# A change to a kernel

A Trainium2 kernel in raw Bass. Each change is traced through the code before it is run; then its result is given, and at the end why.

## The inputs

From the reference program:

~~~python
D_MODEL = 1024
BATCH = 1
SEQ = 256
DEPTH = 1
PLE_DIM = 256
MOBA_HEADS = 8
MOBA_HEAD_DIM = D_MODEL // 16
MOBA_WIDTH = MOBA_HEADS * MOBA_HEAD_DIM
MOBA_BLOCK = 256
MOBA_TOPK = 3
MOBA_Q_CHUNK = 64
RET_HEADS = 4
RET_HEAD_DIM = D_MODEL // 8
RET_WIDTH = RET_HEADS * RET_HEAD_DIM
RET_CHUNK = 256
MIX_WIDTH = MOBA_WIDTH + RET_WIDTH
IN_PROJ_WIDTH = 3 * MOBA_WIDTH + 4 * RET_WIDTH
SEQ_PAD_MULTIPLE = 256
D_FF = 2816
CONV_WIDTH = 3
RMS_EPS = 1e-6
GN_EPS = 1e-5
CHUNK = 64
EPS = 1e-6
ROPE_THETA = 10000.0
A_HEADS = 8
A_DK = 64
A_DV = 64
CONV_K = 4
B_HEADS = 8
B_KV_HEADS = 2
B_HD = 64
IDX_HEADS = 8
IDX_HD = 64
TOPK_MAX = 256
N_GROUPS = 4
EXPERTS_PER_GROUP = 4
N_EXPERTS = N_GROUPS * EXPERTS_PER_GROUP
TOPK_IN_GROUP = 2
D_EXPERT = 256
A_QK_W = A_HEADS * A_DK
A_V_W = A_HEADS * A_DV
B_Q_W = B_HEADS * B_HD
B_KV_W = B_KV_HEADS * B_HD
CONV_W = 2 * A_QK_W + A_V_W
D_IN = sum(n for _, n in IN_SPLITS)
_drawn_inputs = setup_inputs
def setup_inputs(seed=0):
    out = dict(first_inputs(seed))
    for name, value in second_inputs(seed + 1).items():
        if name != "x":
            out[name + "_2"] = value
    return out
def setup_inputs(seed=0):
    import zlib
    import numpy as np
    out = dict(_drawn_inputs(seed))
    spreads = {}
    factors = {'ret_norm': 3.156,
     'conv_b': 2.995,
     'ple_norm': 20.898,
     'b_gate_2': 8.0,
     'a_norm_g_2': 13.444,
     'b_router_group_2': 40.295,
     'b_router_expert_2': 20.314,
     'final_norm_g_2': 8.005,
     'norm2_g_2': 3.646}
    for name, (base, spread) in spreads.items():
        noise = np.random.default_rng([zlib.crc32(name.encode()), seed]).standard_normal(out[name].shape)
        drawn = base * np.exp(spread * noise) if base else spread * noise
        out[name] = jnp.asarray(drawn.astype(out[name].dtype))
    for name, factor in factors.items():
        out[name] = (out[name] * factor).astype(out[name].dtype)
    return out
~~~

## The kernel

This version passes the check below. Parts that the changes do not touch are left out, as marked.

~~~python
from contextlib import ExitStack
import numpy as np
import concourse.bass as bass
from concourse import mybir
from concourse.alu_op_type import AluOpType as ALU
F32 = mybir.dt.float32
F32R = mybir.dt.float32r
I32 = mybir.dt.int32
ACT = mybir.ActivationFunctionType
AX_X = mybir.AxisListType.X
P = 128
S = 256
NT = S // P
D = 1024
KD = D // P
HD = 64
HEADS = 8
RET_HEADS = 4
# ... lines 19 to 24 left out
QUARTER = 1024
RING = 6
LEAD = 4
RMS_EPS = 1e-6
# ... lines 29 to 35 left out
B_FFN = 9
FFN_STEPS = FFN_TILES // 4
# ... lines 38 to 49 stand in the diff
N_BLOCKS = B_MOE + 3
N_QUARTERS = 4 * N_BLOCKS
# ... lines 52 to 72 left out
def feature_block(w):
    return [w[:, f * P:(f + 1) * P].reshape(-1, P, P).transpose(1, 0, 2).reshape(P, -1) for f in range(w.shape[1] // P)]
def token_block(w):
    return [w[2 * q * P:(2 * q + 2) * P].reshape(2, P, -1).transpose(1, 0, 2).reshape(P, -1) for q in range(4)]
def row_block(w):
    return [w[q * P:(q + 1) * P] for q in range(w.shape[0] // P)]
def weight_stream(a):
    w1, w2 = a["w_in"][0], a["w_in_2"][0]
    moba, ret, qs = HEADS * HD, RET_HEADS * P, []
# ... lines 82 to 91 left out
    up, gate, down = feature_block(a["w_up"][0]), feature_block(a["w_gate"][0]), row_block(a["w_down"][0])
# ... lines 93 to 97 left out
    ple = row_block(a["w_ple"][0])
    qs += up[f:] + gate[f:] + ple[:1] + down[f:] + ple[1:]
    for i in range(2):
        qs += token_block(a["w_ple_gate"][0][:, i * 512:(i + 1) * 512])
    col = {}
    at = 0
    for name, n in (("a_q", 512), ("a_k", 512), ("a_v", 512), ("a_z", 512), ("small", 16), ("b_q", 512), ("b_k", 128),
# ... lines 105 to 116 stand in the diff
    halves = [token_block(a["w_out_2"][0][:, i * 512:(i + 1) * 512]) for i in range(2)]
    qs += [halves[c][f] for c, f in WOUT2_ORDER]
# ... lines 119 to 138 left out
def delta_slots():
    first, second = [("decay", 0), ("begin", 0)], [("decay", 1), ("begin", 1)]
# ... lines 141 to 145 left out
def delta_count(table, slots):
    short = sum(step in slots for step in (("old", 3), ("new", 3)))
    return sum(table[kind] for kind, _ in slots) - (short if table is DELTA_VECTOR else 0)
# ... lines 149 to 155 stand in the diff
        out[name] = slice(at, at + n)
        at += n
# ... lines 158 to 227 left out
def program(nc, weights, smalls, x_in, p_in, vec_in, rows, con_in, slot_in, sel_in, pos_in, out):
    ctx = ExitStack()
    with ctx:
        made = {}
        def sem(name):
            if name not in made:
                made[name] = ctx.enter_context(nc.semaphore(name))
            return made[name]
# ... lines 236 to 241 left out
        h_hi = sb("h_hi", KD * S, F32R)
        h_lo = sb("h_lo", KD * S, F32R)
# ... lines 244 to 249 left out
        h_hi, h_lo, g_hi, g_lo = (x[:, :].rearrange("p (k s) -> p k s", s=S) for x in (h_hi, h_lo, g_hi, g_lo))
        p_hi, p_lo = (x[:, :].rearrange("p (k s) -> p k s", s=S) for x in (p_hi, p_lo))
        x_sb = sb("x_sb", NT * D)
        x3 = x_sb[:, :].rearrange("p (t n) -> p t n", t=NT)
        tok_at = nc.sbuf_base
        tok = sb("tok", NT * D)
        tok3 = tok[:, :].rearrange("p (t n) -> p t n", t=NT)
# ... lines 257 to 259 left out
        stat = sb("stat", 160)
        work_at = nc.sbuf_base
        work = sb("work", ARENA)
        def carve(at, *sizes):
            got = []
            for n in sizes:
                got.append(work[:, at:at + n])
                at += n
            assert at <= ARENA, at
            return got
        roots = stat[:, 64:96].rearrange("p (t n) -> p t n", t=NT)
# ... lines 271 to 276 stand in the diff
        (mq, mk, mv, rq, rk, rv, rg, rg_tanh, bias, ret_s, con1, p_raw, small_raw) = carve(
            1536, 1024, 1024, 1024, 1024, 1024, 1024, 1024, 1024, HEADS * S, 768, CON_N - CON_KEPT, PLE_CHUNKS * S, KD * 44)
        dist, decay = con1[:, 0:S], con1[:, S:]
# ... lines 280 to 290 stand in the diff
        aq, ak, av, gates = (a.rearrange("p (f s) -> p f s", s=S) for a in (aq, ak, av, gates))
        az = az.rearrange("p (t n) -> p t n", t=NT)
        (bq, iq, bk, ik, bv, _, index, masks) = carve(
            ATTENTION, 1024, 1024, 512, S, S, 2048, NT * S, NT * S)
        (ik_bv,) = carve(ATTENTION + 2560, 512)
        bq, iq, bk, ik = (a.rearrange("p (f s) -> p f s", s=S) for a in (bq, iq, bk, ik))
        bv = bv.rearrange("p (t n) -> p t n", t=NT)
        index, masks = (a.rearrange("p (t n) -> p t n", t=NT) for a in (index, masks))
        silu_tanh = carve(ATTENTION + 6144, 1024)[0].rearrange("p (b n) -> p b n", b=2)
        squares = carve(ATTENTION + 3072, 2048)[0].rearrange("p (b n) -> p b n", b=4)
        roots_wide = carve(ATTENTION + 3072, 2048)[0].rearrange("p (t n) -> p t n", t=NT)
# ... lines 302 to 317 left out
        (_, _, _, _, e_act, selectors, comb, comb_t, route, slot_con, slot_route, logit_rows) = carve(0, TILES * D, TILES * D, NT * SLOTS, TILES * S, 1024, DENSE * P, NT * N_EXPERTS, S, 354, SLOT_CON_N,
                          200, S)
# ... lines 320 to 353 left out
        (beta, beta_root, beta_half, decay_g, index_w, soft_a, soft_b) = (
            sb(n, NT * HEADS)[:, :].rearrange("p (t h) -> p t h", t=NT)
            for n in ("beta", "beta_root", "beta_half", "decay_g", "index_w", "soft_a", "soft_b"))
# ... lines 357 to 362 left out
        eps = sb("eps", 3)
        def routes(at, n):
            return route[:, at:at + n].rearrange("p (t n) -> p t n", t=NT)
        logits, keys, first, second, masked = (routes(64 * i, NT * n) for i, n in enumerate((20, 16, 16, 16, 16)))
# ... lines 367 to 379 left out
        def pair(u):
            return bank[2 * (u % 2)], bank[2 * (u % 2) + 1]
# ... lines 382 to 404 left out
                    sp.wait_ge(sem("quarter_done"), 4 * (B_MOE + 2))
# ... lines 406 to 411 left out
                        sp.wait_ge(sem("quarter_done"), N_QUARTERS + freed)
# ... lines 413 to 439 left out
        def _(act_e):
# ... lines 441 to 450 left out
            def hi(q, base=0):
# ... lines 452 to 456 left out
                if not isinstance(n, int) or n >= RING:
                    act_e.wait_ge(sem("quarter_done"), n - (RING - 1))
                nc.scalar.activation(w_hi[:, ring(q)], raw[:, ring(q)], ACT.Copy).then_inc(sem("hi_done"), 1)
            def slot_hi_quarter(i):
# ... lines 461 to 464 left out
                act_e.wait_ge(sem("quarter_done"), n - (RING - 1))
                nc.scalar.activation(w_hi[:, ring(n)], slot_quarter(i), ACT.Copy).then_inc(sem("slot_hi_done"), 1)
# ... lines 467 to 472 stand in the diff
                second_squares.count += 1
                act_e.wait_ge(sem("second_squares"), second_squares.count)
                act_e.wait_ge(sem("first_squares"), second_squares.count)
                nc.scalar.activation(stat[:, 2:4], stat[:, 0:2], ACT.Sqrt, bias=eps[:, 0:1]).then_inc(sem("norm_rooted"), 1)
            second_squares.count = 0
            def norm_hi(n, gain):
                for k in range(KD):
                    act_e.wait_ge(sem("norm_turned"), 4 * n + k // 2 + 1)
                    nc.scalar.activation(h_hi[:, k, :], bank[4 + k // 2][:, (k % 2) * S:(k % 2 + 1) * S], ACT.Copy,
                                         scale=v(gain, k)).then_inc(sem("h_hi_done"), 1)
            def exp(n):
                p = moba_p[:, n % 2 * 384:(n % 2 + 1) * 384]
                for t, part in ((0, p[:, 0:P]), (1, p[:, P:384])):
                    act_e.wait_ge(sem("negated_ready"), 2 * n + t + 1)
                    i = 2 * (n % HEADS) + t
                    nc.scalar.activation(part, part, ACT.Exp, bias=stat[:, 32 + i:33 + i], scale=-1.0,
                                         accum_out=stat[:, 48 + i:49 + i]).then_inc(sem("p_ready"), 1)
            def p_turned_copy(n):
                act_e.wait_ge(sem("p_turned"), n + 1)
                if n >= 2:
                    act_e.wait_ge(sem("head_out"), n - 1)
                nc.scalar.copy(moba_pt[:, n % 2 * 384:(n % 2 + 1) * 384], bank[6 + n % 2][:, 0:384])\
                    .then_inc(sem("pt_ready"), 1)
# ... lines 496 to 522 left out
                act_e.wait_ge(sem("quarter_done"), 4 * B_RG + 4)
# ... lines 524 to 536 left out
            act_e.wait_ge(sem("pair_free0"), 10)
# ... lines 538 to 542 left out
                    act_e.wait_ge(sem("quarter_done"), b + 2)
# ... lines 544 to 572 left out
            for q in range(4 * B_PLE_DOWN, 4 * B_PLE_GATE):
                hi(q + LEAD)
            prepare_root()
# ... lines 576 to 602 stand in the diff
                    act_e.wait_ge(sem("quarter_done"), 4 * b + 4)
                    nc.scalar.copy(dst, pair(u)[i][:, :]).then_inc(sem("unturned_stored"), 1)
# ... lines 605 to 615 stand in the diff
                    nc.scalar.activation(silu_tanh[:, i, :], src[:, 2 * i:2 * i + 2, :], ACT.Tanh, scale=0.5)\
                        .then_inc(sem("silu_tanh_ready"), 1)
# ... lines 618 to 621 left out
            def gate_tanh(i):
                for f in range(4):
                    act_e.wait_ge(sem("quarter_done"), 4 * (B_GATES + i) + 4)
                    k = 4 * i + f
                    ins = nc.scalar.activation(gates[:, k, :], pair(31 + i)[f // 2][:, f % 2 * S:(f % 2 + 1) * S], ACT.Tanh,
                                               scale=0.5, bias=gate_bias[:, k:k + 1])
                    if f % 2:
                        ins.then_inc(sem(f"pair_free{(31 + i) % 2}"), 1)
# ... lines 630 to 667 left out
            def root():
# ... lines 669 to 671 left out
                for i in range(2):
                    of = slice(8 * i, 8 * i + 8)
                    nc.scalar.activation(roots[:, :, of], sums[:, :, of], ACT.Sqrt, scale=(float(HD), 1.0)[i],
                                         bias=root_bias[:, i:i + 1]).then_inc(sem("rooted"), 1)
                act_e.wait_ge(sem("beta_ready"), 1)
                nc.scalar.activation(beta_root[:, :, :], beta[:, :, :], ACT.Sqrt).then_inc(sem("rooted"), 1)
            for q in range(4 * B_IQ, 4 * B_WOUT2):
                tick = q - 4 * B_IQ
                if tick == 2:
                    act_e.wait_ge(sem("constants_loaded"), 16 * N_CONSTANT_LOADS)
                    act_e.wait_ge(sem("soft_in_ready"), 1)
                    nc.scalar.activation(beta[:, :, :], small_tok[:, :, 0:8], ACT.Tanh, scale=0.5)
                    nc.scalar.activation(rate[:, :], row[:, ROW["a_log"]], ACT.Exp)
                    nc.scalar.activation(soft_b[:, :, :], soft_b[:, :, :], ACT.Exp).then_inc(sem("soft_exp"), 1)
# ... lines 686 to 696 stand in the diff
                if tick == 4 * (B_PROJ + 1 - B_IQ):
                    prepare_root()
                    act_e.wait_ge(sem("o_summed"), 1)
                    nc.scalar.activation(stat[:, 96:112], stat[:, 64:80], ACT.Sqrt, scale=1.0 / HD, bias=eps[:, 0:1])\
# ... lines 701 to 735 stand in the diff
            act_e.dma_start(slot_con, slot_in).then_inc(sem("slot_constants_loaded"), 16)
# ... lines 737 to 742 left out
            act_e.wait_ge(sem("pair_free0"), 42)
            second_squares()
            norm_hi(4, "norm2")
            for t in range(NT):
                act_e.wait_ge(sem("x_normed"), 4 * NT + t + 1)
                nc.scalar.activation(tok_hi[t], tok3[:, t, :], ACT.Copy).then_inc(sem("tok_hi_done"), 1)
            first = 4 * B_MOE
# ... lines 750 to 758 left out
                act_e.wait_ge(sem("quarter_done"), first + 4 * i + 2)
# ... lines 760 to 785 left out
                    act_e.wait_ge(sem("quarter_done"), N_QUARTERS + slot_at(s, 5) + 1)
# ... lines 787 to 789 left out
                act_e.wait_ge(sem("quarter_done"), N_QUARTERS + slot_at(s, 3) + 1)
# ... lines 791 to 806 left out
        def _(pe):
            mm = nc.tensor.matmul
            def three(dst, w, h, start, stop, weight_stationary):
                passes = ((0, 0), (0, 1), (1, 0)) if weight_stationary else ((0, 0), (1, 0), (0, 1))
                for n, (i, j) in enumerate(passes):
                    a, b = (w[i], h[j]) if weight_stationary else (h[j], w[i])
                    ins = mm(dst, a, b, start=start and n == 0, stop=stop and n == 2, skip_group_check=True)
                return ins
            def quarter(q):
                return w_hi[:, ring(q)], w_lo[:, ring(q)]
            def await_quarter(n):
                pe.wait_ge(sem("lo_done"), n + 1)
            def await_pair(u):
                if u >= 2:
                    pe.wait_ge(sem(f"pair_free{u % 2}"), 2 * (u // 2))
# ... lines 822 to 830 left out
                        pe.wait_ge(sem("h_lo_done"), KD * norm + k + 1)
                    ins = three(dst, [x[:, k, :] for x in w], [x[:, k, :] for x in h], k == 0, k == KD - 1, True)
                ins.then_inc(sem("quarter_done"), 1)
            def feature_project(b, u, beside=lambda f: None, norm=None, middle=lambda f: None):
                await_pair(u)
                for f in range(4):
                    beside(f)
                    q = 4 * b + f
                    feature_quarter(q, q, pair(u)[f // 2][:, f % 2 * S:(f % 2 + 1) * S], norm=None if f else norm,
                                    middle=lambda: middle(f))
            def token_quarter(q, u, f, h):
                await_quarter(q)
# ... lines 843 to 848 left out
                ins.then_inc(sem("quarter_done"), 1)
            def token_project(b, u, h=(h_hi, h_lo), beside=lambda f: None, norm=None):
                await_pair(u)
                for f in range(4):
                    beside(f)
# ... lines 854 to 859 stand in the diff
                for t in range(NT):
                    for c in range(2):
                        ins = three(banks[2 * t + c][:, :], [x[:, c * 512:(c + 1) * 512] for x in w],
                                    [x[:, k, t * P:(t + 1) * P] for x in h], start, stop, False)
                ins.then_inc(sem("quarter_done"), 1)
            def norm_turn(n):
                for k in range(KD):
                    for t in range(NT):
                        if k == 0:
                            pe.wait_ge(sem("x_normed"), NT * n + t + 1)
                        ins = nc.tensor.transpose(bank[4 + k // 2][:, k % 2 * S + t * P:k % 2 * S + (t + 1) * P],
# ... lines 871 to 876 stand in the diff
                    pe.wait_ge(sem("negated_ready"), 2 * (n - 1))
                for t in range(NT):
                    ins = mm(bank[4 + n % 2][:, t * P:t * P + (t + 1) * P], q3[at:at + HD, f, t * P:(t + 1) * P],
                             k3[at:at + HD, kf(f), 0:(t + 1) * P], start=True, stop=True)
                ins.then_inc(sem("scores_ready"), 1)
            def turn_p(n):
                p = moba_p[:, n % 2 * 384:(n % 2 + 1) * 384]
                pe.wait_ge(sem("p_ready"), 2 * n + 2)
                if n >= 2:
                    pe.wait_ge(sem("head_stored"), 2 * (n - 1))
                for i in range(3):
                    ins = nc.tensor.transpose(bank[6 + n % 2][:, i * P:(i + 1) * P], p[:, i * P:(i + 1) * P], ident)
                ins.then_inc(sem("p_turned"), 1)
            def head_out(n, v3, at):
# ... lines 891 to 896 left out
                    .then_inc(sem("head_out"), 1)
# ... lines 898 to 990 left out
            pe.wait_ge(sem("pair_free0"), n + 10)
# ... lines 992 to 994 left out
            row_quarter(q, q, bank[0:4], (p_hi, p_lo), 0, True, False)
# ... lines 996 to 1005 stand in the diff
                    c = slice(at + k * n, at + (k + 1) * n)
                    ins = three(bank[4][0:n, 0:S], (sm_hi[:, c], sm_lo[:, c]), [x[:, k, :] for x in (h_hi, h_lo)],
                                k == 0, k == KD - 1, True)
                ins.then_inc(sem("small_rows_ready"), 1)
                pe.wait_ge(sem("small_rows_stored"), 1 + (norm == 4))
# ... lines 1011 to 1038 left out
            def kv_project(b, u):
                await_pair(u)
# ... lines 1041 to 1045 left out
                await_quarter(q)
# ... lines 1047 to 1051 left out
                ins.then_inc(sem("quarter_done"), 1)
            def second_beside(tick):
                if tick in (6, 7, 10, 11, 13, 14):
# ... lines 1055 to 1073 stand in the diff
                    mix_turn(4)
                    spread_roots(2)
# ... lines 1076 to 1086 left out
            def spread_roots(i):
                pe.wait_ge(sem("roots_widened"), i // 2 + 1)
# ... lines 1089 to 1102 left out
                pe.wait_ge(sem("g_masked_ready"), 2 * (t + 1))
# ... lines 1104 to 1217 left out
            def beside(block_):
                first = 4 * (block_ - B_IQ)
                return {"beside": lambda f: second_beside(first + f)}
# ... lines 1221 to 1232 stand in the diff
                for f in range(4):
                    q = 4 * (B_PROJ + i) + f
                    second_beside(q - 4 * B_IQ)
# ... lines 1236 to 1239 left out
                    if f % 2 == 0:
                        await_pair(u)
                    if f == 0:
                        pe.wait_ge(sem("mix_lo_done"), 12 + 4 * i)
                    await_quarter(q)
# ... lines 1245 to 1251 left out
                    ins.then_inc(sem("quarter_done"), 1)
# ... lines 1253 to 1327 left out
                        pe.wait_ge(sem("pair_free0"), 44)
# ... lines 1329 to 1336 left out
                ins.then_inc(sem("quarter_done"), 1)
# ... lines 1338 to 1362 left out
                ins.then_inc(sem("quarter_done"), 1)
# ... lines 1364 to 1390 left out
        def _(dve):
            V = nc.vector
            chain = [0]
            def link(ins):
                chain[0] += 1
                ins.then_inc(sem("vector_link"), 1)
                dve.wait_ge(sem("vector_link"), chain[0])
            def rsqrt(y, root, v_):
                link(V.reciprocal(y, root))
                link(V.tensor_tensor(root, y, y, ALU.mult))
                link(V.scalar_tensor_tensor(root, root, -0.5, v_, ALU.mult, ALU.mult))
                link(V.scalar_tensor_tensor(y, root, 1.5, y, ALU.add, ALU.mult))
# ... lines 1403 to 1414 left out
                            .then_inc(sem("x_normed"), 1)
            norm.count = 0
            def norm_lo(n, gain):
                for k in range(KD):
                    dve.wait_ge(sem("h_hi_done"), KD * n + k // 2 * 2 + 2)
                    V.scalar_tensor_tensor(h_lo[:, k, :], bank[4 + k // 2][:, k % 2 * S:(k % 2 + 1) * S], v(gain, k),
                                           h_hi[:, k, :].bitcast(F32), ALU.mult, ALU.subtract)\
                        .then_inc(sem("h_lo_done"), 1)
            def store_pair(b, u, dsts):
                for i, dst in enumerate(dsts):
                    dve.wait_ge(sem("quarter_done"), 4 * b + 4)
# ... lines 1426 to 1437 left out
            def store_head(n, at):
                dve.wait_ge(sem("head_out"), n + 1)
                i = 2 * (n % HEADS)
                link(V.reciprocal(stat[:, 48 + i:50 + i], stat[:, 48 + i:50 + i]))
                for t in range(NT):
                    V.tensor_scalar(tok3[:, t, at:at + HD], bank[6 + n % 2][:, 384 + HD * t:448 + HD * t],
                                    stat[:, 48 + i + t:49 + i + t], None, ALU.mult).then_inc(sem("head_stored"), 1)
# ... lines 1445 to 1515 left out
                    .then_inc(sem("pair_free0"), 1)
# ... lines 1517 to 1538 left out
            dve.wait_ge(sem("pair_free0"), 8)
# ... lines 1540 to 1546 left out
                    dve.wait_ge(sem("quarter_done"), done)
# ... lines 1548 to 1552 left out
            dve.wait_ge(sem("pair_free0"), 10)
# ... lines 1554 to 1558 left out
            def ffn_up(b, i, n_up, f):
# ... lines 1560 to 1571 left out
                dve.wait_ge(sem("quarter_done"), b + 4)
# ... lines 1573 to 1575 left out
                V.tensor_tensor(g_lo[:, 2 * i:2 * i + 2, :], act[:, i, :].rearrange("p (f s) -> p f s", s=S),
                                g_hi[:, 2 * i:2 * i + 2, :].bitcast(F32), ALU.subtract).then_inc(sem("act_lo_done"), 1)
# ... lines 1578 to 1584 left out
            for t in range(NT):
                for c in range(2):
                    dve.wait_ge(sem("quarter_done"), 4 * B_PLE_DOWN + 3)
                    part = x3[:, t, c * 512:(c + 1) * 512]
                    V.tensor_tensor(part, bank[4 + 2 * t + c][:, :], part, ALU.add).then_inc(sem("x_summed"), 1)
            dve.wait_ge(sem("x_summed"), 4)
            norm(2)
            for t in range(NT):
                for c in range(2):
                    dve.wait_ge(sem("quarter_done"), 4 * B_PLE_DOWN + 4)
# ... lines 1595 to 1629 stand in the diff
                return a.unsqueeze(1).broadcast_to([a.shape[0], n, a.shape[1]])
# ... lines 1631 to 1646 left out
            V.tensor_tensor(decay_g, decay_g, each_of(rate[:, :], NT), ALU.mult).then_inc(sem("g_ready"), 1)
            def rope(r):
# ... lines 1649 to 1655 stand in the diff
                V.tensor_tensor(x, plain, each_of(cos, n), ALU.mult).then_inc(sem(f"pair_free{u % 2}"), 1)
                dve.wait_ge(sem("rope_added"), 2 * r + 1)
# ... lines 1658 to 1664 stand in the diff
                        if back > 1:
                            dve.wait_ge(sem("conv2_step"), 8 * n + 4 * (back - 2) + f + 1)
                        c = dst[:, f, back:S]
# ... lines 1668 to 1671 left out
                        elif f % 2:
                            ins.then_inc(sem(f"pair_free{u % 2}"), 1)
            def silu2(n, dst):
                for i in range(2):
                    dve.wait_ge(sem("silu_tanh_ready"), 2 * n + i + 1)
                    x = dst[:, 2 * i:2 * i + 2, :]
                    V.scalar_tensor_tensor(x, silu_tanh[:, i, :].rearrange("p (f s) -> p f s", s=S), 1.0, x,
                                           ALU.add, ALU.mult).then_inc(sem("silu_done"), 1)
# ... lines 1680 to 1726 left out
            index_add(2)
            choose_keys()
# ... lines 1729 to 1756 stand in the diff
                V.tensor_tensor(x, x, bank[4 + i % 2][:, :].rearrange("p (f s) -> p f s", s=S), ALU.mult)\
# ... lines 1758 to 1767 stand in the diff
                    V.tensor_tensor(dst, each_of(con[:, CON[mask]], HEADS), spread(decay_g[:, t, :], CHUNK), ALU.mult)\
                        .then_inc(sem("g_masked_ready"), 1)
# ... lines 1770 to 1778 left out
            def delta_begin(n, t):
                k, val = (b[:, :].rearrange("p (h c) -> p h c", c=HD) for b in (bank[4], bank[5]))
                dve.wait_ge(sem("beta_half_ready"), 1)
# ... lines 1782 to 1870 left out
                dve.wait_ge(sem("quarter_done"), 4 * (B_PROJ + i) + f + 1)
# ... lines 1872 to 1909 left out
            dve.wait_ge(sem("pair_free0"), 42)
# ... lines 1911 to 1938 left out
                dve.wait_ge(sem("norm_turned"), 20)
# ... lines 1940 to 1978 left out
                dve.wait_ge(sem("quarter_done"), 4 * (B_MOE + i) + 4)
# ... lines 1980 to 2042 left out
                    dve.wait_ge(sem("quarter_done"), N_QUARTERS)
# ... lines 2044 to 2100 left out
~~~

## The check

Each version is built for the chip and then run in the instruction-level simulator with its race detector on. The run must end, and the outputs must be finite and agree with the reference within bounds. A version can fail by a data race, a semaphore race, a deadlock, NaN or inf, wrong values, a read of memory that it has not written, or a refusal by the build. The simulator fills memory that was never written with NaN and refuses most reads of bytes that still belong to an earlier tile.

## Change 1, to the kernel above

~~~diff
--- before.py
+++ after.py
@@ -38,12 +38,12 @@
 B_FFN_LAST = B_FFN + 3 * FFN_STEPS
 B_PLE_DOWN = B_FFN_LAST + 1
 B_PLE_GATE = B_PLE_DOWN + 1
-B_IQ = B_PLE_GATE + 2
+B_AZ = B_PLE_GATE + 2
+B_IQ = B_AZ + 1
 B_KV = B_IQ + 1
 B_BQ = B_KV + 1
 B_AQ = B_BQ + 1
-B_AZ = B_AQ + 3
-B_GATES = B_AZ + 1
+B_GATES = B_AQ + 3
 B_PROJ = B_GATES + 4
 B_WOUT2 = B_PROJ + 2
 B_MOE = B_WOUT2 + 2
@@ -105,12 +105,12 @@
                     ("b_v", 128), ("i_q", 512), ("i_k", 64), ("i_w", 8), ("gate_a", D), ("gate_b", D)):
         col[name] = w2[:, at:at + n]
         at += n
-    qs += feature_block(col["i_q"])
+    qs += token_block(col["a_z"]) + feature_block(col["i_q"])
     kv = [col["b_k"][:, :HD], col["b_k"][:, :HD], col["b_k"][:, HD:], col["b_k"][:, HD:], col["i_k"], col["i_k"]]
     qs += feature_block(np.concatenate(kv + [col["b_v"]], axis=1)) + feature_block(col["b_q"])
     for name in ("a_q", "a_k", "a_v"):
         qs += feature_block(col[name])
-    qs += token_block(col["a_z"]) + feature_block(col["gate_a"]) + feature_block(col["gate_b"])
+    qs += feature_block(col["gate_a"]) + feature_block(col["gate_b"])
     for name in ("w_proj_b_2", "w_proj_a_2"):
         tiles = feature_block(a[name][0])
         qs += [np.concatenate(tiles[i:i + 2], axis=1) for i in range(0, 8, 2)]
@@ -149,7 +149,8 @@
 ATTENTION = 1536 + 4096 + 2 * KD * S
 HEAD_TICK = 19
 DELTA_SLOTS = delta_slots()
-DELTA_START = 2 * (HEAD_TICK + 10)
+HEAD_PAIRS = HEADS // 2
+DELTA_START = 2 * (HEAD_TICK + HEAD_PAIRS + 3)
 def columns(*sizes):
     at, out = 0, {}
     for name, n in sizes:
@@ -271,6 +272,8 @@
         agg = stat[:, 112:128].rearrange("p (g s) -> p g s", s=2)
         bank = [ctx.enter_context(nc.psum_tensor(f"bank{i}", [P, 512], F32)) for i in range(8)]
         ident = con[:, CON["ident"]]
+        def tile_bank(t, k):
+            return bank[4 + 2 * t + k // 4][:, k % 4 * P:(k % 4 + 1) * P]
         def v(name, i=0, n=1):
             return vec[:, VEC[name].start + i:VEC[name].start + i + n]
         (moba_p, moba_pt) = carve(0, 768, 768)
@@ -280,11 +283,12 @@
         mq, mk, rq, rk = (a.rearrange("p (f s) -> p f s", s=S) for a in (mq, mk, rq, rk))
         mv, rv, rg, rg_tanh = (a.rearrange("p (t n) -> p t n", t=NT) for a in (mv, rv, rg, rg_tanh))
         bias = bias.rearrange("p (h s) -> p h s", s=S)
-        (conv, act, ple, ple_tanh, norm_row) = carve(1536, 2 * 512, 2 * 512, NT * D, NT * 512, D)
+        (conv, act, ple, _, norm_row) = carve(1536, 2 * 512, 2 * 512, NT * D, NT * 512, D)
         conv = conv.rearrange("p (b f s) -> p b f s", b=2, s=S)
         act = act.rearrange("p (b n) -> p b n", b=2)
         ple3 = ple.rearrange("p (t n) -> p t n", t=NT)
-        ple_tanh = ple_tanh.rearrange("p (t n) -> p t n", t=NT)
+        gain_squares = carve(1536, NT * D)[0].rearrange("p (t n) -> p t n", t=NT)
+        double = stat[:, 32:64].rearrange("p (t n) -> p t n", t=NT)
         cos, sin = carve(ARENA - 512, S, S)
         (angle, turns) = carve(ARENA - 1024, S, S)
         (aq, ak, av, az, gates) = carve(1536, 1024, 1024, 1024, 1024, 2 * KD * S)
@@ -467,6 +471,8 @@
             def prepare_root():
                 act_e.wait_ge(sem("eps_ready"), 1)
                 nc.scalar.activation(eps[:, 2:3], eps[:, 0:1], ACT.Sqrt)
+            def prepare_tanh():
+                nc.scalar.activation(eps[:, 2:3], eps[:, 0:1], ACT.Tanh)
             def second_squares():
                 nc.scalar.activation(tok3[:, 1, :], x3[:, 1, :], ACT.Square, scale=D ** -0.5, accum_out=stat[:, 1:2])\
                     .then_inc(sem("second_squares"), 1)
@@ -576,27 +582,66 @@
             act_e.wait_ge(sem("x_summed"), 4)
             second_squares()
             norm_hi(2, "ple_norm")
-            for q in range(4 * B_PLE_GATE, 4 * B_IQ):
-                hi(q + LEAD)
-            for n in range(2):
-                for t in range(NT):
-                    act_e.wait_ge(sem("quarter_done"), 4 * (B_PLE_GATE + n) + 4)
-                    if n == 1:
-                        act_e.wait_ge(sem("ple_added"), t + 1)
-                    nc.scalar.activation(ple_tanh[:, t, :], pair(22 + n)[t][:, :], ACT.Tanh, scale=0.5)\
-                        .then_inc(sem(f"pair_free{n}"), 1)
+            def norm_hi_tile(n, gain, t, ks):
+                for k in ks:
+                    act_e.wait_ge(sem("norm_turned") if t else sem("first_turned"), k // 4 * 2 + 2 + (4 * n if t else 0))
+                    nc.scalar.activation(h_hi[:, k, t * P:(t + 1) * P], tile_bank(t, k), ACT.Copy,
+                                         scale=v(gain, k)).then_inc(sem("h_hi_done" if t else "first_h_hi"), 1)
+            def ple_tanh(c, t):
+                if c == 0:
+                    act_e.wait_ge(sem("quarter_done"), 4 * B_PLE_GATE + 4)
+                elif t == 0:
+                    act_e.wait_ge(sem("gate_first"), 1)
+                else:
+                    act_e.wait_ge(sem("quarter_done"), 4 * B_PLE_GATE + 8)
+                gate = pair(22 + c)[t][:, :]
+                nc.scalar.activation(gate, gate, ACT.Tanh, scale=0.5).then_inc(sem("ple_tanh_ready"), 1)
+            def plain_squares(c, t):
+                act_e.wait_ge(sem(f"pair_free{c}"), 22 + t + 1)
+                of = slice(c * 512, (c + 1) * 512)
+                nc.scalar.activation(tok3[:, t, of], x3[:, t, of], ACT.Square, scale=D ** -0.5, accum_out=double[:, t, c:c + 1])\
+                    .then_inc(sem("plain_squares"), 1)
+            def gained_squares(c, t):
+                act_e.wait_ge(sem("gained"), NT * c + t + 1)
+                of = slice(c * 512, (c + 1) * 512)
+                nc.scalar.activation(gain_squares[:, t, of], ple3[:, t, of], ACT.Square, scale=D ** -0.5,
+                                     accum_out=double[:, t, 2 + c:3 + c]).then_inc(sem("gained_squares"), 1)
+            def double_root(t):
+                act_e.wait_ge(sem("double_summed"), t + 1)
+                nc.scalar.activation(double[:, t, 8:10], double[:, t, 4:6], ACT.Sqrt).then_inc(sem("double_rooted"), 1)
+            first = 4 * B_PLE_GATE + LEAD
+            for q in range(4):
+                hi(first + q)
+            for t in range(NT):
+                ple_tanh(0, t)
+            for q in range(4, 6):
+                hi(first + q)
+            for t in range(NT):
+                plain_squares(0, t)
+                gained_squares(0, t)
+            ple_tanh(1, 0)
             prepare_root()
-            act_e.wait_ge(sem("ple_added"), 2 * NT)
-            for t in range(NT):
-                nc.scalar.activation(tok3[:, t, :], x3[:, t, :], ACT.Square, scale=D ** -0.5, accum_out=stat[:, 20 + t:21 + t])\
-                    .then_inc(sem("double_squares"), 1)
-            act_e.wait_ge(sem("double_squares"), NT)
-            act_e.wait_ge(sem("gained"), NT)
-            nc.scalar.activation(tok3[:, 1, :], ple3[:, 1, :], ACT.Square, scale=D ** -0.5, accum_out=stat[:, 23:24])\
-                .then_inc(sem("double_squares"), 1)
-            act_e.wait_ge(sem("double_summed"), 1)
-            nc.scalar.activation(stat[:, 16:20], stat[:, 8:12], ACT.Sqrt).then_inc(sem("double_rooted"), 1)
-            norm_hi(3, "norm1")
+            plain_squares(1, 0)
+            gained_squares(1, 0)
+            double_root(0)
+            prepare_tanh()
+            for q in range(6, 8):
+                hi(first + q)
+            ple_tanh(1, 1)
+            norm_hi_tile(3, "norm1", 0, range(4))
+            plain_squares(1, 1)
+            norm_hi_tile(3, "norm1", 0, range(4, KD))
+            prepare_root()
+            gained_squares(1, 1)
+            double_root(1)
+            for q in range(8, 10):
+                hi(first + q)
+            norm_hi_tile(3, "norm1", 1, range(KD))
+            for q in range(10, 12):
+                hi(first + q)
+            for t in range(NT):
+                act_e.wait_ge(sem("quarter_done"), 4 * B_AZ + 4)
+                nc.scalar.activation(tok3[:, t, 512:D], pair(24)[t][:, :], ACT.Tanh, scale=0.5).then_inc(sem("az_tanh_ready"), 1)
             act_e.wait_ge(sem("first_out"), NT)
             def store(b, u, dsts):
                 for i, dst in enumerate(dsts):
@@ -605,11 +650,11 @@
             def conv2_first(n, dst):
                 for f in range(4):
                     act_e.wait_ge(sem("quarter_done"), 4 * (B_AQ + n) + 4)
-                    nc.scalar.activation(dst[:, f, :], pair(27 + n)[f // 2][:, f % 2 * S:(f % 2 + 1) * S], ACT.Copy,
+                    nc.scalar.activation(dst[:, f, :], pair(28 + n)[f // 2][:, f % 2 * S:(f % 2 + 1) * S], ACT.Copy,
                                          scale=v("conv_w2", (4 * n + f) * 4 + 3)).then_inc(sem("conv2_first"), 1)
             def silu2(n, src):
                 for i in range(2):
-                    u = 27 + n
+                    u = 28 + n
                     act_e.wait_ge(sem(f"pair_free{u % 2}"), 2 * (u // 2) + i + 1)
                     if n:
                         act_e.wait_ge(sem("silu_done"), 2 * (n - 1) + i + 1)
@@ -686,11 +731,11 @@
                     act_e.wait_ge(sem("soft_exp"), 1)
                     nc.scalar.activation(soft_b[:, :, :], soft_b[:, :, :], ACT.Ln, bias=1.0).then_inc(sem("soft_ready"), 1)
                 if tick == 4:
-                    store(B_IQ, 24, (iq[:, 0:2, :], iq[:, 2:4, :]))
+                    store(B_IQ, 25, (iq[:, 0:2, :], iq[:, 2:4, :]))
                 if tick == 8:
-                    store(B_KV, 25, (bk[:, :, :], ik_bv))
+                    store(B_KV, 26, (bk[:, :, :], ik_bv))
                 if tick == 12:
-                    store(B_BQ, 26, (bq[:, 0:2, :], bq[:, 2:4, :]))
+                    store(B_BQ, 27, (bq[:, 0:2, :], bq[:, 2:4, :]))
                 if tick in (16, 20, 24):
                     n = (tick - 16) // 4
                     conv2_first(n, (aq, ak, av)[n])
@@ -701,35 +746,33 @@
                         .then_inc(sem("o_rooted"), 1)
                     for k in range(4):
                         mix_hi(k, 12 + k, v("a_norm"))
+                pairs = tick - HEAD_TICK
+                for n in (2 * pairs - 2, 2 * pairs - 1):
+                    if 0 <= n < HEADS:
+                        p_turned_copy(HEADS + n)
+                for n in (2 * pairs, 2 * pairs + 1):
+                    if 0 <= n < HEADS:
+                        exp(HEADS + n)
                 delta_slot(2 * tick, delta_step)
                 hi(q + LEAD)
                 delta_slot(2 * tick + 1, delta_step)
                 if tick in (12, 13, 14):
                     index_relu(tick - 12)
-                if tick in (18, 22, 26):
-                    n = (18, 22, 26).index(tick)
+                if tick in (18, 22, 25):
+                    n = (18, 22, 25).index(tick)
                     silu2(n, (aq, ak, av)[n])
-                if tick == 25:
+                if tick == 23:
                     for i in range(4):
                         act_e.wait_ge(sem("silu_done"), 4)
                         nc.scalar.square(squares[:, i, :], (aq, ak)[i // 2][:, 2 * (i % 2):2 * (i % 2) + 2, :])\
                             .then_inc(sem("squared"), 1)
-                if tick == 28:
-                    for t in range(NT):
-                        act_e.wait_ge(sem("quarter_done"), 4 * B_AZ + 4)
-                        nc.scalar.activation(tok3[:, t, 0:512], pair(30)[t][:, :], ACT.Tanh, scale=0.5)\
-                            .then_inc(sem("az_tanh_ready"), 1)
-                if 1 <= tick - HEAD_TICK <= HEADS:
-                    p_turned_copy(HEADS + tick - HEAD_TICK - 1)
-                if 0 <= tick - HEAD_TICK < HEADS:
-                    exp(HEADS + tick - HEAD_TICK)
-                if tick == HEAD_TICK + HEADS:
+                if tick == HEAD_TICK + HEAD_PAIRS + 1:
                     root()
-                if tick == HEAD_TICK + HEADS + 1:
+                if tick == HEAD_TICK + HEAD_PAIRS + 2:
                     for k in range(4, 8):
                         mix_hi(k, 4 + k)
-                if tick >= 32 and tick % 4 == 0 and tick < 48:
-                    gate_tanh((tick - 32) // 4)
+                if tick >= 28 and tick % 4 == 0 and tick < 44:
+                    gate_tanh((tick - 28) // 4)
                 if q >= 4 * (B_PROJ + 1) + 1:
                     merged_hi(q - 4 * (B_PROJ + 1) - 1)
             merged_hi(3)
@@ -854,6 +897,17 @@
                     if norm is not None:
                         pe.wait_ge(sem("h_lo_done"), KD * norm + 2 * f + 2)
                     token_quarter(4 * b + f, u, f, h)
+            def token_half(q, u, f, t):
+                if t == 0:
+                    await_quarter(q)
+                w = [x.rearrange("p (k c) -> p k c", c=512) for x in quarter(q)]
+                for j in range(2):
+                    k = 2 * f + j
+                    ins = three(pair(u)[t][:, :], [x[:, j, :] for x in w],
+                                [x[:, k, t * P:(t + 1) * P] for x in (h_hi, h_lo)], k == 0, k == KD - 1, False)
+                if t:
+                    ins.then_inc(sem("quarter_done"), 1)
+                return ins
             def row_quarter(n, q, banks, h, k, start, stop):
                 await_quarter(n)
                 w = quarter(q)
@@ -871,6 +925,12 @@
                                                   tok3[:, t, k * P:(k + 1) * P], ident)
                     if k % 2:
                         ins.then_inc(sem("norm_turned"), 1)
+            def norm_turn_tile(n, t):
+                pe.wait_ge(sem("x_normed"), NT * n + t + 1)
+                for k in range(KD):
+                    ins = nc.tensor.transpose(tile_bank(t, k), tok3[:, t, k * P:(k + 1) * P], ident)
+                    if k % 2:
+                        ins.then_inc(sem("norm_turned" if t else "first_turned"), 1)
             def scores(n, q3, k3, kf):
                 f, at = n % HEADS // 2, HD * (n % 2)
                 if n >= 2:
@@ -996,10 +1056,23 @@
             down_block(4 * B_FFN_LAST, 5, n, False, True, 2)
             row_quarter(q + 3, q + 3, bank[0:4], (p_hi, p_lo), 1, False, True)
             norm_turn(2)
-            for i in range(2):
-                token_project(B_PLE_GATE + i, 22 + i, norm=None if i else 2)
+            token_project(B_PLE_GATE, 22, norm=2)
+            await_pair(23)
+            for t in range(NT):
+                for f in range(4):
+                    ins = token_half(4 * (B_PLE_GATE + 1) + f, 23, f, t)
+                if t == 0:
+                    ins.then_inc(sem("gate_first"), 1)
+            norm_turn_tile(3, 0)
+            await_pair(24)
+            for f in range(4):
+                pe.wait_ge(sem("first_h_lo"), 2 * f + 2)
+                token_half(4 * B_AZ + f, 24, f, 0)
+            norm_turn_tile(3, 1)
+            for f in range(4):
+                pe.wait_ge(sem("h_lo_done"), KD * 3 + 2 * f + 2)
+                token_half(4 * B_AZ + f, 24, f, 1)
             pe.wait_ge(sem("constants_loaded"), 16 * N_CONSTANT_LOADS)
-            norm_turn(3)
             def small_project(norm, at, n, done, small_rows):
                 for k in range(KD):
                     pe.wait_ge(sem("h_lo_done"), KD * norm + max(k + 1, 2))
@@ -1055,19 +1128,22 @@
                     rotate((6, 7, 10, 11, 13, 14).index(tick))
                 if tick in (12, 13, 14):
                     index_scores(tick - 12)
-                n = tick - HEAD_TICK
-                if 1 <= n <= HEADS:
-                    turn_p(HEADS + n - 1)
-                if n == 0:
+                pairs = tick - HEAD_TICK
+                for n in (2 * pairs - 4, 2 * pairs - 3):
+                    if 0 <= n < HEADS:
+                        head_out(HEADS + n, bv, HD * (n // 4))
+                if pairs == 0:
                     pe.wait_ge(sem("masks_ready"), NT)
                     pe.wait_ge(sem("rope_added"), 12)
-                if 0 <= n < HEADS:
-                    scores(HEADS + n, bq, bk, lambda f: f // 2)
-                if 2 <= n < HEADS + 2:
-                    head_out(HEADS + n - 2, bv, HD * ((n - 2) // 4))
-                if n == HEADS:
+                for n in (2 * pairs, 2 * pairs + 1):
+                    if 0 <= n < HEADS:
+                        scores(HEADS + n, bq, bk, lambda f: f // 2)
+                for n in (2 * pairs - 2, 2 * pairs - 1):
+                    if 0 <= n < HEADS:
+                        turn_p(HEADS + n)
+                if pairs == HEAD_PAIRS + 1:
                     square_sums()
-                if n == HEADS + 1:
+                if pairs == HEAD_PAIRS + 2:
                     spread_roots(0)
                     spread_roots(1)
                     pe.wait_ge(sem("head_stored"), 4 * HEADS)
@@ -1221,12 +1297,11 @@
             def with_middle(block_):
                 first = 4 * (block_ - B_IQ)
                 return beside(block_) | {"middle": lambda f: delta_slot(2 * (first + f) + 1, delta_step)}
-            feature_project(B_IQ, 24)
-            kv_project(B_KV, 25)
-            feature_project(B_BQ, 26, **with_middle(B_BQ))
+            feature_project(B_IQ, 25)
+            kv_project(B_KV, 26)
+            feature_project(B_BQ, 27, **with_middle(B_BQ))
             for i in range(3):
-                feature_project(B_AQ + i, 27 + i, **with_middle(B_AQ + i))
-            token_project(B_AZ, 30, **beside(B_AZ))
+                feature_project(B_AQ + i, 28 + i, **with_middle(B_AQ + i))
             for i in range(4):
                 feature_project(B_GATES + i, 31 + i, **with_middle(B_GATES + i))
             for i in range(2):
@@ -1595,35 +1670,49 @@
                     V.tensor_copy(ple3[:, t, c * 512:(c + 1) * 512], bank[2 * t + c][:, :])\
                         .then_inc(sem(f"pair_free{t}"), 1)
             norm_lo(2, "ple_norm")
-            for c in range(2):
-                for t in range(NT):
-                    dve.wait_ge(sem(f"pair_free{c}"), 22 + t + 1)
-                    link(V.scalar_tensor_tensor(ple_tanh[:, t, :], ple_tanh[:, t, :], 1.0,
-                                                ple3[:, t, c * 512:(c + 1) * 512], ALU.add, ALU.mult))
-                    part = x3[:, t, c * 512:(c + 1) * 512]
-                    V.scalar_tensor_tensor(part, ple_tanh[:, t, :], 0.5, part, ALU.mult, ALU.add)\
-                        .then_inc(sem("ple_added"), 1)
-            dve.wait_ge(sem("ple_added"), 2 * NT)
+            def ple_add(c, t):
+                of = slice(c * 512, (c + 1) * 512)
+                gate = pair(22 + c)[t][:, :]
+                dve.wait_ge(sem("ple_tanh_ready"), NT * c + t + 1)
+                link(V.scalar_tensor_tensor(gate, gate, 1.0, ple3[:, t, of], ALU.add, ALU.mult))
+                V.scalar_tensor_tensor(x3[:, t, of], gate, 0.5, x3[:, t, of], ALU.mult, ALU.add)\
+                    .then_inc(sem(f"pair_free{c}"), 1)
+                dve.wait_ge(sem(f"pair_free{c}"), 22 + t + 1)
+                V.tensor_tensor(ple3[:, t, of], x3[:, t, of], norm_row[:, of], ALU.mult).then_inc(sem("gained"), 1)
+            def double_norm(t):
+                x = double[:, t, :]
+                dve.wait_ge(sem("plain_squares"), NT + t + 1)
+                link(V.scalar_tensor_tensor(x[:, 5:6], x[:, 0:1], RMS_EPS, x[:, 1:2], ALU.add, ALU.add))
+                dve.wait_ge(sem("gained_squares"), NT + t + 1)
+                link(V.tensor_tensor(x[:, 6:7], x[:, 2:3], x[:, 3:4], ALU.add))
+                V.scalar_tensor_tensor(x[:, 4:5], x[:, 5:6], RMS_EPS, x[:, 6:7], ALU.mult, ALU.add)\
+                    .then_inc(sem("double_summed"), 1)
+                dve.wait_ge(sem("double_rooted"), t + 1)
+                rsqrt(x[:, 10:12], x[:, 8:10], x[:, 4:6])
+                V.tensor_scalar(tok3[:, t, :], ple3[:, t, :], x[:, 10:11], None, ALU.mult).then_inc(sem("x_normed"), 1)
+            def norm_lo_tile(n, gain, t):
+                of = slice(t * P, (t + 1) * P)
+                for k in range(KD):
+                    dve.wait_ge(sem("h_hi_done" if t else "first_h_hi"), k // 4 * 4 + 4 + (KD * n if t else 0))
+                    V.scalar_tensor_tensor(h_lo[:, k, of], tile_bank(t, k), v(gain, k), h_hi[:, k, of].bitcast(F32),
+                                           ALU.mult, ALU.subtract)\
+                        .then_inc(sem("h_lo_done" if t else "first_h_lo"), 1)
             dve.wait_ge(sem("norm_row_loaded"), 16)
-            for t in (1, 0):
-                V.tensor_tensor(ple3[:, t, :], x3[:, t, :], norm_row, ALU.mult).then_inc(sem("gained"), 1)
-            dve.wait_ge(sem("gained"), NT)
-            dve.wait_ge(sem("double_squares"), 1)
-            link(V.tensor_tensor_reduce(tok3[:, 0, :], ple3[:, 0, :], ple3[:, 0, :], 1.0 / D, 0.0, ALU.mult, ALU.add,
-                                        stat[:, 22:23]))
-            dve.wait_ge(sem("double_squares"), 3)
-            link(V.tensor_scalar(stat[:, 10:12], stat[:, 20:22], RMS_EPS, None, ALU.add))
-            V.scalar_tensor_tensor(stat[:, 8:10], stat[:, 10:12], RMS_EPS, stat[:, 22:24], ALU.mult, ALU.add)\
-                .then_inc(sem("double_summed"), 1)
-            dve.wait_ge(sem("double_rooted"), 1)
-            rsqrt(stat[:, 12:16], stat[:, 16:20], stat[:, 8:12])
-            for t in range(NT):
-                V.tensor_scalar(tok3[:, t, :], ple3[:, t, :], stat[:, 12 + t:13 + t], None, ALU.mult)\
-                    .then_inc(sem("x_normed"), 1)
-            norm_lo(3, "norm1")
-            for t in range(NT):
-                V.tensor_scalar(x3[:, t, :], ple3[:, t, :], stat[:, 14 + t:15 + t], None, ALU.mult)\
-                    .then_inc(sem("first_out"), 1)
+            for t in range(NT):
+                ple_add(0, t)
+            ple_add(1, 0)
+            double_norm(0)
+            ple_add(1, 1)
+            norm_lo_tile(3, "norm1", 0)
+            double_norm(1)
+            norm_lo_tile(3, "norm1", 1)
+            for t in range(NT):
+                V.tensor_scalar(x3[:, t, :], ple3[:, t, :], double[:, t, 11:12], None, ALU.mult).then_inc(sem("first_out"), 1)
+            for t in range(NT):
+                dve.wait_ge(sem("first_out"), NT)
+                dve.wait_ge(sem("az_tanh_ready"), t + 1)
+                V.scalar_tensor_tensor(az[:, t, :], tok3[:, t, 512:D], 1.0, pair(24)[t][:, :], ALU.add, ALU.mult)\
+                    .then_inc(sem("pair_free0"), 1)
             def spread(column, n):
                 return column.unsqueeze(2).broadcast_to([column.shape[0], column.shape[1], n])
             def each_of(a, n):
@@ -1649,7 +1738,7 @@
                 x = (iq[:, 0:2, :], iq[:, 2:4, :], ik[:, 0:1, :], bk[:, :, :], bq[:, 0:2, :], bq[:, 2:4, :])[r]
                 n = x.shape[1]
                 dve.wait_ge(sem("rotated"), r + 1)
-                u = 24 + r // 2
+                u = 25 + r // 2
                 plain = pair(u)[(0, 1, 1, 0, 0, 1)[r]][:, 0:n * S].rearrange("p (f s) -> p f s", s=S)
                 turned = bank[6 + r % 2][:, 0:n * S].rearrange("p (f s) -> p f s", s=S)
                 V.tensor_tensor(turned, turned, each_of(sin, n), ALU.mult).then_inc(sem("rope_added"), 1)
@@ -1658,7 +1747,7 @@
                 dve.wait_ge(sem(f"pair_free{u % 2}"), 2 * (u // 2) + r % 2 + 1)
                 V.tensor_tensor(x, x, turned, ALU.add).then_inc(sem("rope_added"), 1)
             def conv2(n, dst):
-                u = 27 + n
+                u = 28 + n
                 dve.wait_ge(sem("conv2_first"), 4 * n + 4)
                 for back in (1, 2, 3):
                     for f in range(4):
@@ -1729,28 +1818,26 @@
             conv2(0, aq)
             silu2(0, aq)
             dve.wait_ge(sem("masks_ready"), NT)
-            for k in range(HEADS + 2):
-                if k < HEADS:
-                    negate(HEADS + k, lambda t: masks[:, t, 0:(t + 1) * P])
-                if k == 1:
+            for pairs in range(HEAD_PAIRS + 2):
+                for n in (2 * pairs - 4, 2 * pairs - 3):
+                    if n >= 0:
+                        store_head(HEADS + n, 512 + HD * n)
+                for n in (2 * pairs, 2 * pairs + 1):
+                    if n < HEADS:
+                        negate(HEADS + n, lambda t: masks[:, t, 0:(t + 1) * P])
+                if pairs == 1:
                     conv2(1, ak)
-                if k == 4:
+                if pairs == 3:
                     silu2(1, ak)
-                if k == HEADS + 1:
-                    dve.wait_ge(sem("rooted"), 3)
-                    V.tensor_scalar(beta_half, beta_root, 0.5, None, ALU.mult).then_inc(sem("beta_half_ready"), 1)
-                    link(V.reciprocal(roots, roots))
-                    link(V.tensor_tensor(roots[:, :, 8:16], roots[:, :, 8:16], beta_root, ALU.mult))
-                    for i in range(2):
-                        V.tensor_copy(roots_wide[:, :, 512 * i:512 * (i + 1)].rearrange("p t (h c) -> p t h c", c=HD),
-                                      roots[:, :, 8 * i:8 * i + 8].unsqueeze(3).broadcast_to([P, NT, 8, HD]))\
-                            .then_inc(sem("roots_widened"), 1)
-                if k >= 2:
-                    store_head(HEADS + k - 2, 512 + HD * (k - 2))
-                if k == 5:
-                    conv2(2, av)
-                if k == 8:
-                    silu2(2, av)
+            conv2(2, av)
+            dve.wait_ge(sem("rooted"), 3)
+            V.tensor_scalar(beta_half, beta_root, 0.5, None, ALU.mult).then_inc(sem("beta_half_ready"), 1)
+            link(V.reciprocal(roots, roots))
+            link(V.tensor_tensor(roots[:, :, 8:16], roots[:, :, 8:16], beta_root, ALU.mult))
+            for i in range(2):
+                V.tensor_copy(roots_wide[:, :, 512 * i:512 * (i + 1)].rearrange("p t (h c) -> p t h c", c=HD),
+                              roots[:, :, 8 * i:8 * i + 8].unsqueeze(3).broadcast_to([P, NT, 8, HD]))\
+                    .then_inc(sem("roots_widened"), 1)
             for i in range(4):
                 dve.wait_ge(sem("roots_spread"), i + 1)
                 x = (aq, ak)[i // 2][:, 2 * (i % 2):2 * (i % 2) + 2, :]
@@ -1758,10 +1845,8 @@
                     .then_inc(sem("qk_normed"), 1)
             for k in range(4, 8):
                 mix_lo(k, 4 + k)
-            for t in range(NT):
-                dve.wait_ge(sem("az_tanh_ready"), t + 1)
-                V.scalar_tensor_tensor(az[:, t, :], tok3[:, t, 0:512], 1.0, pair(30)[t][:, :], ALU.add, ALU.mult)\
-                    .then_inc(sem("pair_free0"), 1)
+            silu2(2, av)
+            dve.wait_ge(sem("silu_done"), 6)
             def delta_masks(t):
                 dve.wait_ge(sem("g_ready"), 1)
                 for dst, mask in ((g_upper[t], "upper_c"), (g_tri[t], "tri_c")):
~~~

### Trace

1. Hunks in order.
- `B_AZ` moves behind `B_PLE_GATE`; `weight_stream` moves `token_block(col["a_z"])` to match.
- `DELTA_START` goes from 2·29 = 58 to 2·26 = 52; `HEAD_PAIRS` = 4.
- `tile_bank(t, k)`: banks 4, 5 for t = 0, banks 6, 7 for t = 1.
- `gain_squares` = work[1536:3584] over `conv` and `act`; `double` = stat[32:64].
- ScalarE: the PLE gate and norm 3 are split by tile, with new semaphores `first_turned`, `first_h_hi`, `gate_first`, `ple_tanh_ready`, `plain_squares`, `gained_squares`. The a_z tanh goes to `tok3[:, t, 512:D]` from pair 24.
- Pair numbers of iq, kv, bq, aq, ak, av rise by one; heads run two per tick; `silu2`, squares, `root`, `gate_tanh` change ticks.
- TensorE: `token_half`, `norm_turn_tile`, paired heads.
- VectorE: `ple_add`, `double_norm`, `norm_lo_tile`, the early `az` write, the paired loop, `conv2(2)` and `silu2(2)` moved later.

2. Ring. Let G = 4·B_PLE_GATE. `hi(n)` waits for `quarter_done` ≥ n − 5. Block G+4..G+7 increments only in the t = 1 pass. Can a `hi` block something that pass needs?
- `hi(G+8)`, `hi(G+9)` need G+3, G+4, which come from pair 22.
- `ple_tanh(1, 0)` waits `gate_first`, raised after the t = 0 pass.
- `hi(G+10)`, `hi(G+11)` need G+5, G+6 from the t = 1 pass, which has no ScalarE wait.
- `hi(G+12)`, `hi(G+13)` need G+7, G+8.
- `hi(G+14)`, `hi(G+15)` need G+9, G+10 from the a_z t = 1 pass, which needs `h_lo_done` 26 and 28. These come from `norm_hi_tile(3, …, 1, …)`, issued before those `hi` calls.

No cycle forms on the printed lines. The place of GpSimd's weight-low step is left out.

3. Tile counts.
- `first_turned` rises 4 times; ScalarE waits 2 for k = 0..3 (bank 4 complete) and 4 for k = 4..7.
- For t = 1, `norm_turned` runs 12 → 16 and the waits are 14, 16.
- `h_hi_done` runs 24 → 32 with waits 28, 32; `h_lo_done` waits are 26..32.
- The later `norm_turned` wait of 20 still fits.
- ScalarE and VectorE are kept apart per bank by the k // 4 grouping.

Does the write of `h_hi[:, k, 0:128]` hit the t = 1 gate matmuls? Those read columns 128:256. Both are ordered anyway, since `first_turned` follows them in TensorE order.

4. `pair_free`. `ple_add(c, t)` raises `pair_free{c}` to 23, 24. `await_pair(24)` needs `pair_free0` ≥ 24, given by `ple_add(0, 1)`. The `az` writes give 25, 26, which `await_pair(26)` needs. Even pairs up to 34 still give two increments each, as do odd ones, so the constants 42 and 44 stand. `rope` with u = 25 waits `pair_free1` at 25, 26, matching its own increments.

5. `double`. ScalarE accumulates columns 0..3 and VectorE reads them after `plain_squares` and `gained_squares` reach NT + t + 1. The order (0,0), (0,1), (1,0), (1,1) gives 3 for tile 0 and 4 for tile 1. Column 4 is read by `rsqrt` after `double_rooted`, which follows `double_summed`. `tok3[:, t, :]` is overwritten after both `plain_squares` of that tile. The a_z tanh waits `quarter_done` 4·B_AZ + 4, later than the transposes that read `tok3`. `x3` is rewritten after `plain_squares` 4 was seen.

6. `az` = work[4608:5632] lies inside `ple` = work[3584:5632], on `ple3[:, 1, :]`. Is it written while `ple3` is read? `dve.wait_ge(sem("first_out"), NT)` stands before it, and `gained_squares` 4 was seen in `double_norm(1)`. Those waits order it.

7. Paired heads by tick, TensorE order `head_out`, `scores`, `turn_p`:
- 19: scores 8, 9.
- 20: scores 10, 11; turn 8, 9.
- 21: out 8, 9; scores 12, 13; turn 10, 11.
- 22: out 10, 11; scores 14, 15; turn 12, 13.
- 23: out 12, 13; turn 14, 15.
- 24: out 14, 15; `square_sums`.

`scores(12)` needs `negated_ready` 22, from `negate(11)` in trip 1. `turn_p(10)` needs `head_stored` 18, from `store_head(8)` in trip 2, which needs out 8 and the earlier `conv2(1, ak)`. That needs `conv2_first(1)` at ScalarE tick 20 and quarters up to tick 19. ScalarE's `silu2(1)` at tick 22 waits on `conv2(1)`, already issued. VectorE's `silu2(1)` in trip 3 precedes `store_head(12)` and needs only ScalarE tick 22. `exp(10)` follows `p_turned_copy(8)`, which waits `p_turned` 9, so `moba_p` is free. The body of `negate` is left out, so its guard for the same buffer is not checked.

8. Ticks 23 to 27. Squares at ScalarE tick 23 wait `silu_done` 4 and feed `square_sums` at TensorE tick 24. `conv2_first(2)` at ScalarE tick 24 needs quarters to tick 23. `root()` at tick 24 follows it. `spread_roots` at TensorE tick 25 needs `roots_widened`, after `conv2(2)` and `rooted` 3, both reachable. ScalarE's `silu2(2)` at tick 25 waits `pair_free0` 31, 32 from `conv2(2)`. `await_pair(31)` at tick 24 needs `pair_free1` 30 from `conv2(1)`. `gate_tanh(0)` at tick 28 needs quarters 24..27, since B_GATES − B_IQ = 6. The bodies of `square_sums`, `mix_hi` and the delta steps are left out.

9. Banks 4 and 5 at tick 24. Does `square_sums` meet a `negate` read? Its banks are not printed. `turn_p(15)` precedes it and waits `p_ready` 32, which follows `negated_ready` 32.

10. Moved `silu2(2, av)`. The new `dve.wait_ge(sem("silu_done"), 6)` follows it, so later VectorE steps and any TensorE step gated on them see `av` complete. Does `silu_tanh` get overwritten early? ScalarE waits `silu_done` 2(n−1) + i + 1 = 3, 4.

11. New neighbours on ScalarE. `eps[:, 2:3]` is now written by `prepare_root()`, `prepare_tanh()` and `prepare_root()` again, none with an increment.
- Between the first two, `double_root(0)` waits `double_summed` 1, which descends from the increment of `gained_squares(1, 0)`, issued after `prepare_root()`.
- Between `prepare_tanh()` and the next `prepare_root()` no wait in `plain_squares(1, 1)` is on ScalarE output of tile 0, but it waits `pair_free1` 24. That comes from `ple_add(1, 1)`, which waits `ple_tanh_ready` 4, raised by `ple_tanh(1, 1)` after `prepare_tanh()`.

The order thus rests on a later ScalarE instruction's completion. The Trainium skill, page "PSUM — Partial Sum Buffer", states that the ScalarE queue is strict FIFO. It does not say that completion of a later instruction implies that an earlier write has landed. The bytes are never read, so values cannot change.

12. PSUM in place. `ple_tanh(1, 0)` works on bank 2 while TensorE writes bank 3, a different bank. VectorE touches each gate only after `ple_tanh_ready`, and `link` separates its two uses. Each instruction has one fp32 PSUM tensor input, which is legal. Each group starts with `k == 0`, which overwrites the bank. `norm_turn_tile(3, 1)` writes banks 6, 7, last read in `norm_lo(2)`, before `x_normed` 8 on VectorE; `h_lo_done` 24 was seen by TensorE in pair 22.

13. Weighing. The printed lines show consistent counts, no wait cycle and no illegal operand. The riskiest new access is the `az` write over `ple3[:, 1, :]`, closed by `dve.wait_ge(sem("first_out"), NT)`. The remaining exposure is a race in the compressed head and delta schedule, where `negate` and the delta steps are left out, and the repeated `eps` write. The forecast is that the version passes.

Verdict before the run: it passes the check (chance of passing: 62 in 100).

### Result

The version passed the check.

## Why change 1 passed

A near version failed with a data race:

~~~text
RaceCondition: Single-core race (core 0)
WRITE(work) without proper synchronization with prior op READ(work) which is DVE instruction #515, but this WRITE is only synchronized with DVE instructions through #508.
Prior Instruction I-8422 : DVE TensorScalarPtr wait:S[silu_tanh_ready]>=5 out=[dt.float32@work_set+3584:[[18688, 128], [1, 512]]] in=[dt.float32@work_set+15872:[[18688, 128], [1, 512]], 1, dt.float32@work_set+3584:[[18688, 128], [1, 512]]] op0=AluOpType.add reverse0=False op1=AluOpType.mult reverse1=False apply_transpose=False is_tensor_scalar_addr=False is_scalar_tensor_tensor=True is_tensor_tensor_scan=False negate_second_output=False  update:S[silu_done]++1
[cut]
~~~

From that version to this one:

~~~diff
--- before.py
+++ after.py
@@ -1847,4 +1847,5 @@
                 mix_lo(k, 4 + k)
             silu2(2, av)
+            dve.wait_ge(sem("silu_done"), 6)
             def delta_masks(t):
                 dve.wait_ge(sem("g_ready"), 1)
~~~

The weak place is the moved `silu2(2, av)`. Before the change it ran at `k == 8`, and the `link(...)` waits at `k == HEADS + 1` followed it on VectorE. Now it is the last printed VectorE step before the delta steps, with no printed `link` between.

The message matches this call. I-8422 waits `silu_tanh_ready` ≥ 5, which is n = 2, i = 0. It works in place on `av` at 1536 + 2·1024 = 3584. It reads `silu_tanh[:, 0, :]` at `ATTENTION` + 6144 = 9728 + 6144 = 15872.

A later write to `work` was ordered only through DVE #508, and this read is #515. The writer is cut from the message. I-8422 reads both `av` and `silu_tanh`, and the carve of the delta buffers is left out, so the printed text names neither the writer nor the overwritten bytes.

The rule comes from the message: a write over bytes that VectorE read earlier needs a wait or an explicit drain covering that read. `dve.wait_ge(sem("silu_done"), 6)` supplies it: three calls of two increments make 6, so both reads have finished before VectorE continues.

The Trainium skill, page "VectorE: DVE Perf Modes", measures stale data for a same-engine read after write. It gives no measurement for write after read, so harm on a chip from the near version is open (not run).

The trace in hindsight. Step 10 quoted the deciding wait, but as making `av` complete for later readers. The message shows a write after a read. For `silu_tanh`, step 10 tested only ScalarE as overwriter. Step 13 ranked the `az` write riskiest, while the near run failed at `silu2(2, av)`.

Step 7 is false in "`negated_ready` 22, from `negate(11)`". By the waits in `exp`, `negate(n)` ends at 2n + 2, so 22 comes from `negate(10)`, also in trip 1.

Steps 2, 7, 8 and 9 rested on left-out lines, as does "never read" in step 11. The pass settles, for the simulator only, the doubts over the repeated `eps[:, 2:3]` write and the compressed head and delta schedule.

To carry over. When a VectorE step is moved past the `link` or wait that used to follow it, list every buffer it reads as well as writes. Check that a wait or an explicit drain covering it precedes the next phase that may reuse those `work` bytes under another name.
